# A change to a kernel

A Trainium2 kernel in raw Bass. Each change is traced through the code before it is run; then its result is given, and at the end why.

## The inputs

From the reference program:

~~~python
D_MODEL = 1024
BATCH = 1
SEQ = 512
DEPTH = 1
CTX_LEN = 256
GRID_W = 64
GDN_HEADS = 4
GDN_HEAD_DIM = 128
GDN_WIDTH = GDN_HEADS * GDN_HEAD_DIM
CONV_W = 5
CHUNK = 64
ROPE_BASE = 10000.0
NA_HEADS = 8
NA_HEAD_DIM = 64
NA_WIDTH = NA_HEADS * NA_HEAD_DIM
NA_ROWS = 8
NA_COLS = 16
MIX_WIDTH = GDN_WIDTH + NA_WIDTH
IN_COLS = 4 * GDN_WIDTH + 4 * GDN_HEADS + 3 * NA_WIDTH
N_EXPERTS = 16
CAPACITY_FACTOR = 2
D_EXPERT = 1024
EPS = 1e-6
DEPTH_2 = 2
N_META = 16
D_MIX = D_MODEL
D_POOL = D_MIX // 4
D_CONV = D_MIX // 4
D_RET = D_MIX - D_POOL - D_CONV
POOL_WINDOWS = (2, 4, 8, 16)
N_POOL_GROUPS = len(POOL_WINDOWS)
POOL_GROUP = D_POOL // N_POOL_GROUPS
CONV_WIDTH = 31
RET_HEADS = 4
RET_HEAD_DIM = D_RET // RET_HEADS
D_FF = ((8 * D_MODEL // 3 + 63) // 64) * 64
D_IN = D_POOL + 2 * D_CONV + 4 * D_RET
DEEPNORM_ALPHA = (2.0 * DEPTH_2) ** 0.25
DEEPNORM_BETA = (8.0 * DEPTH_2) ** -0.25
LN_EPS = 1e-5
_drawn_inputs = setup_inputs
def setup_inputs(seed=0):
    out = dict(first_inputs(seed))
    for name, value in second_inputs(seed + 1).items():
        if name != "x":
            out[name + "_2"] = value
    return out
def setup_inputs(seed=0):
    import zlib
    import numpy as np
    out = dict(_drawn_inputs(seed))
    spreads = {}
    factors = {'b_mod': 3.33,
     'norm_ffn': 2.715,
     'a_log': 3.447,
     'gdn_norm': 3.768,
     'na_rpb': 8.0,
     'pool_scale_2': 5.206,
     'conv_db_2': 8.0,
     'conv_ln_g_2': 6.159,
     'conv_ln_b_2': 8.0,
     'ret_gn_g_2': 5.336}
    for name, (base, spread) in spreads.items():
        noise = np.random.default_rng([zlib.crc32(name.encode()), seed]).standard_normal(out[name].shape)
        drawn = base * np.exp(spread * noise) if base else spread * noise
        out[name] = __import__('jax').numpy.asarray(drawn.astype(out[name].dtype))
    for name, factor in factors.items():
        out[name] = (out[name] * factor).astype(out[name].dtype)
    return out
~~~

## The kernel

This version passes the check below. Parts that the changes do not touch are left out, as marked.

~~~python
import numpy as np
import concourse.bass as bass
from concourse import mybir
from contextlib import ExitStack
F32 = mybir.dt.float32
F32R = mybir.dt.float32r
U32 = mybir.dt.uint32
ALU = mybir.AluOpType
ACT = mybir.ActivationFunctionType
AX = mybir.AxisListType
P = 128
D = 1024
DK = D // P
T, TC = 512, 256
TT, TCT, NT = T // P, TC // P, (T + TC) // P
HG, DH = 4, 128
# ... lines 17 to 27 left out
SLOT = 4096
# ... lines 29 to 31 left out
NL, NMETA = 2, 16
L = T + NMETA
LH = L // 2
# ... lines 35 to 41 left out
HALF = SLOT // 2
CW = 31
RH, RD = 4, 128
# ... lines 45 to 58 left out
def table1():
# ... lines 60 to 76 left out
    cos = np.concatenate([np.cos(row), np.cos(row), np.cos(col), np.cos(col)], -1)
    sin = np.concatenate([-np.sin(row), np.sin(row), -np.sin(col), np.sin(col)], -1)
# ... lines 79 to 114 left out
    out, at = {}, 0
# ... lines 116 to 121 left out
        self.arena, self.at, self.end, self.base = arena, start, end, base
# ... lines 123 to 132 left out
class PhaseSems:
# ... lines 134 to 139 left out
    def clear(self, sp):
        at = sorted(s.num for s in self.held)
        for i, n in enumerate(at):
            if not i or at[i - 1] != n - 1:
                first = n
            if i + 1 == len(at) or at[i + 1] != n + 1:
                sp.sem_clear(range(first, n + 1))
# ... lines 147 to 154 left out
def build(nc, A, out):
    with ExitStack() as ctx:
        def sem(name):
            return ctx.enter_context(nc.semaphore(name))
        TOTAL = 53100
        arena_at = -(-nc.sbuf_base // 32) * 32
        arena = nc.alloc_sbuf_tensor_at("arena", [P, TOTAL], F32, offset=arena_at)
        PS = ctx.enter_context(nc.psum_tensor("PS", [P, 8, 512], F32))
# ... lines 163 to 165 left out
        E = dict(nc=nc, A=A, out=out, sem=sem, arena=arena, PS=PS, slots=slots, arrived=arrived,
# ... lines 167 to 172 left out
        E["rows"] = nc.dram_tensor("mod_rows", (2, D), F32, kind="Internal").ap()
# ... lines 174 to 177 left out
def first_block(E):
    nc, A, arena, PS, slots = (E[k] for k in ("nc", "A", "arena", "PS", "slots"))
    sem = PhaseSems(nc)
# ... lines 181 to 184 left out
    B.at = RING * SLOT + HT_AT
    C = {k: tab[:, a:a + n] for k, (a, n) in o1.items()}
# ... lines 187 to 192 left out
    B.at = ht_at + DK * NT * P
# ... lines 194 to 222 left out
    S = Map(arena, RING1 * SLOT, RING * SLOT)
# ... lines 224 to 229 left out
    R = Map(arena, rest_at, E["TOTAL"])
# ... lines 231 to 233 left out
    part = Map(arena, rest_at + 2 * SLOT, E["TOTAL"]).take(2, 512)
# ... lines 235 to 249 left out
    OUTROW = [None, None, GT1, SH2, A2, GT2]
# ... lines 251 to 274 left out
    def part_of(j):
        return (part_late if j in (2, 3) else part)[:, j % 2, :]
    def mod_biased(dve, j, bank):
        dve.wait_ge(part_ps, j + 1)
        dve.wait_ge(bias_in, 32 * (j // 4 + 1))
        nc.vector.tensor_tensor(part_of(j), PS[:, bank, :], brow[:, j % 4, :], ALU.add).then_inc(part_sb, 1)
# ... lines 281 to 301 left out
    with nc.Block("modulate") as block:
# ... lines 303 to 320 left out
        def _(act):
# ... lines 322 to 327 left out
            nc.scalar.activation(cs, cv, ACT.Silu).then_inc(c_silu, 1)
# ... lines 329 to 409 left out
def attention(E, V):
    nc, A, arena, PS, slots = (E[k] for k in ("nc", "A", "arena", "PS", "slots"))
    sem = V["sem"]
    used, C, yT, sm = E["used"], V["C"], V["yT"], V["sm"]
# ... lines 414 to 416 left out
    R = Map(arena, V["rest_at"], E["TOTAL"])
# ... lines 418 to 421 left out
    S = Map(arena, V["ctx_at"] + SLOT, RING * SLOT)
# ... lines 423 to 439 left out
    OUTROW, part, part_late, sel, nffn, shT, a1T = (V[k] for k in ("OUTROW", "part", "part_late", "sel", "nffn", "shT", "a1T"))
# ... lines 441 to 488 left out
    with nc.Block("na_project") as block:
# ... lines 490 to 506 left out
        def _(pe):
            def mod_row(g):
                first, second = mod_step(g)
                if second is not None:
# ... lines 511 to 515 left out
                    nc.tensor.matmul(PS[:, 7, :], sel[:, 0, :], part[:, second % 2, :], start=True, stop=True).then_inc(mod_ps, 1)
            def mod_piece(g):
                first, second = mod_step(g)
# ... lines 519 to 597 left out
        def _(dve):
# ... lines 599 to 611 left out
            for g in range(len(groups)):
# ... lines 613 to 621 left out
                first, second = mod_step(g)
# ... lines 623 to 634 left out
                if first is not None:
                    if first >= M0 + 2:
                        dve.wait_ge(mod_ps, first - M0 - 1)
# ... lines 638 to 675 left out
    sem = attend_sem
# ... lines 677 to 695 left out
            V["sem"].clear(sp)
# ... lines 697 to 825 left out
    V["sem"].release()
# ... lines 827 to 832 left out
def delta_rule(E, V):
    nc, A, arena, PS, slots = (E[k] for k in ("nc", "A", "arena", "PS", "slots"))
    sem = PhaseSems(nc)
    used, C, yT, sm = E["used"], V["C"], V["yT"], V["sm"]
# ... lines 837 to 840 left out
    R = Map(arena, V["rest_at"], E["TOTAL"])
    ktok, qT, kT = R.take(NT, 512), R.take(HG, T), R.take(HG, NT * P)
    sq = R.take(2, 512)
    S = Map(arena, RING1 * SLOT, RING * SLOT)
# ... lines 845 to 863 left out
        sem(x) for x in ("tk_ps", "tk_sb", "sq_sb", "ss_sb", "nrm_ready", "nrm_sqrt", "tok_ready", "pad_zero"))
# ... lines 865 to 1078 left out
    with nc.Block("gdn_project") as block:
# ... lines 1080 to 1174 left out
        def _(act):
# ... lines 1176 to 1183 left out
            def evac_proj(lo, hi):
                for gi in range(lo, hi):
# ... lines 1186 to 1190 left out
                    if c == "gate":
                        nc.scalar.activation(by_column(gateT[:, m, :]), columns(PS[:, b, :]), ACT.Silu).then_inc(gp_sb, 1)
# ... lines 1193 to 1201 left out
            def silu(c, lo_m=0, hi_m=CHT):
                for m in range(lo_m, hi_m):
                    act.wait_ge(conv_done, CHT * cidx[c] + m + 1)
                    lo = 2 + TC if c == "q" else 0
                    nc.scalar.activation(acc[:, m, lo:], acc[:, m, lo:], ACT.Silu).then_inc(silu_done, 1)
# ... lines 1207 to 1265 left out
        def _(dve):
# ... lines 1267 to 1297 left out
            def rotated(x, lt):
                cos, sin = (heads(C[k], TT)[:, lt, :] for k in ("cos", "sin"))
# ... lines 1300 to 1648 left out
def experts(E, V):
    nc, A, arena, PS, slots = (E[k] for k in ("nc", "A", "arena", "PS", "slots"))
    sem = PhaseSems(nc)
    used, arrived, C, yT, sm = E["used"], E["arrived"], V["C"], V["yT"], V["sm"]
    GT1, A2, SH2, GT2 = V["GT1"], V["A2"], V["SH2"], V["GT2"]
    chunk_wait = V["chunk_wait"]
    R = Map(arena, V["rest_at"], E["TOTAL"])
# ... lines 1656 to 1661 left out
    S = Map(arena, -(-(RING * SLOT + sum(offsets(table1())[0]["fold"])) // 8) * 8, ht_end)
    pieces = [S.take(DK // 2, 512) for _ in range(3)] + [yT[:, 4:DK, :]]
    y_hi, y_lo = (rounded(f"out_y_{x}", S.at + (2 * i - 6) * HALF // 2, DK, 2 * P) for i, x in enumerate(("hi", "lo")))
# ... lines 1665 to 1700 left out
        sem(x) for x in ("ht_ps", "ht_sb", "lg_ps", "lg_ready", "aff_e", "aff_done", "aft_ps", "aft_sb", "code_done",
                         "ct_ps", "code_zero"))
    def load_expert_chunk(sp, n, s):
        sp.dma_start(slots[s], A["wts"][bass.ds(W1N + RING * n + s, 1), :, :].rearrange("a p n -> (a p) n")).then_inc(arrived[s], 16)
    with nc.Block("route") as block:
# ... lines 1706 to 1806 left out
        def _(act):
# ... lines 1808 to 1822 left out
            for hf in range(OUTC):
                for x in range(4):
                    nc.scalar.activation(out_part(out_hi[hf], x), out_raw(hf, x), ACT.Copy).then_inc(oh_a, 1)
                nc.scalar.activation(of_tile(y_hi, 1 - hf), of_tile(yT, 1 - hf), ACT.Copy).then_inc(yh_a, 1)
# ... lines 1827 to 1842 left out
        def _(dve):
# ... lines 1844 to 1867 left out
            def tile_low(t):
                dve.wait_ge(yh_a, 2 - t)
                nc.vector.tensor_tensor(of_tile(y_lo, t), of_tile(yT, t), of_tile(y_hi, t).bitcast(F32), ALU.subtract).then_inc(yl_v, 1)
# ... lines 1871 to 1928 left out
    tab2, res, lnin, fnw = E["tab2"], E["res"], E["lnin"], E["fnw"]
# ... lines 1930 to 1936 left out
    with nc.Block("experts") as block:
        @block.sync
        def _(sp):
# ... lines 1940 to 1970 left out
            sp.dma_start(res[:, :, 0:NMETA], A["meta"].rearrange("p (k n) -> p k n", k=DK)).then_inc(in_ld, 16)
# ... lines 1972 to 2070 left out
        def _(act):
# ... lines 2072 to 2074 left out
            def pair(i, last=False):
                for j in range(2):
                    (a, b), (c, d) = GATE[j], OWN[j]
                    for half in range(2):
                        act.wait_ge(gu_ps, 4 * i + (2 * j + half + 1))
                        nc.scalar.activation(hs[c:d, half * 512:(half + 1) * 512], PS[a:b, 2 + 2 * j + half, :],
                                             ACT.Silu).then_inc(hs_sb, 1)
# ... lines 2082 to 2193 left out
CSIZE, PIECES, FIRST_ITEM = [], [], []
# ... lines 2195 to 2197 left out
    at = 0
# ... lines 2199 to 2214 left out
for kind in ("ffn", "mixer", "ffn"):
# ... lines 2216 to 2232 left out
S_MIX = S_FFN
# ... lines 2234 to 2237 left out
PARS, NPAR = offsets({k: np.zeros((1, n)) for k, n in [
    ("ln_g", 24), ("ln_b", 24), ("pool_scale", 2), ("conv_db", 2), ("conv_g", 2), ("conv_b", 2), ("gn", 4), ("dw", 2 * CW),
    ("pool_w", 2 * P), ("pw", 2 * 256)]})
def second_block(E):
    nc, A, PS, arrived = (E[k] for k in ("nc", "A", "PS", "arrived"))
# ... lines 2243 to 2245 left out
    sem = E["sem"]
    o2, n2 = offsets(table2())
    B, tab, res, lnin = E["high_map"], E["tab2"], E["res"], E["lnin"]
    C = {k: tab[:, a:a + n] for k, (a, n) in o2.items()}
# ... lines 2250 to 2254 left out
    B.at = -(-B.at // 8) * 8
    h_at = B.at
    B.take(2, DK, L)
    h_hi, h_lo = f32r("h_hi", h_at, DK, L), f32r("h_lo", h_at + DK * L, DK, L)
    par = B.take(NPAR)
    pr = {k: par[:, a:a + n] for k, (a, n) in PARS.items()}
    B.at = -(-B.at // 8) * 8
# ... lines 2262 to 2270 left out
    QN = L // 4
# ... lines 2272 to 2281 left out
    qT, kT, sg, v = M3.take(RH, L), M3.take(RH, L), M3.take(RH, L), M3.take(5, 512)
    u = M3.take(2, CW - 1 + L)
    vsum = M3.take(20)
    acc, ropet, csq = (hT[:, 2 * i:2 * i + 2, :] for i in range(3))
    sT = [hT.rearrange("p a n -> p (a n)")[:, KEY_COL[-1] * i:KEY_COL[-1] * (i + 1)] for i in (1, 0)]
    sq2 = [win2[:, i, 0:L] for i in range(2)]
    y_hi, y_lo = h_hi, h_lo
    def halves(ap):
        return ap.rearrange("p (a n) -> p a n", a=2)
    def bank(b, h=None):
        return PS[:, b:b + 2, 0:LH] if h is None else PS[:, b + h, 0:LH]
    def final(l, w):
        return l == NL - 1 and w == 1
    def toks(ap, fin):
        return ap[:, NMETA:] if fin else halves(ap)
    def sums(b, fin):
        return PS[:, b, :] if fin else bank(b)
    def part(ap, h):
        return ap if h is None else ap[:, h * LH:(h + 1) * LH]
    class Sig:
        def __init__(self, name, per, first=0):
            self.sem, self.per, self.first = sem(name), per, first
        def wait(self, eng, l, n):
            eng.wait_ge(self.sem, n if l is None else l * self.per + (self.first + n))
    class LnSig:
        def __init__(self, name, per, first=None):
            self.per, self.sig = per, Sig(name, 3 * per, per if first is None else first)
            self.sem = self.sig.sem
        def wait(self, eng, l, uu, n):
            self.sig.wait(eng, l, n if l is None else uu * self.per + n)
# ... lines 2312 to 2314 left out
    NU_LN = len(UNITS)
# ... lines 2316 to 2332 left out
    def summed(eng, l, uu, m, h=None):
# ... lines 2334 to 2336 left out
        if uu == 1:
            wo_sb.wait(eng, l, n)
# ... lines 2339 to 2346 left out
    def quads(b, at, x, first, last, mean="mean_d", js=range(4)):
        for j in js:
            mm = nc.tensor.matmul(PS[32 * j:32 * j + 32, b, at:at + QN], C[mean][:, 0:32], x[:, j * QN:(j + 1) * QN], start=first, stop=last)
        return mm
    def spread_quads(b, q):
        for j in range(4):
            mm = nc.tensor.matmul(PS[:, b + j // 2, j % 2 * QN:(j % 2 + 1) * QN], C["pick"][:, j * P:(j + 1) * P], q, start=True, stop=True)
        return mm
    def spread_half(b, q, h):
        r = slice(64 * h, 64 * h + 64)
        for j in (2 * h, 2 * h + 1):
            mm = nc.tensor.matmul(PS[:, b, j % 2 * QN:(j % 2 + 1) * QN], C["pick"][r, j * P:(j + 1) * P], q[r, :], start=True, stop=True)
# ... lines 2359 to 2396 left out
        for kind, k in LN_WORK.get(at, ()):
# ... lines 2398 to 2434 left out
    def ln_dve(dve, l, uu, evacuate):
        def minus(k):
            return nc.vector.tensor_tensor(halves(res[:, k, :]), halves(res[:, k, :]), bank(C_BANK), ALU.subtract)
        def scaled(k):
            nc.vector.scalar_tensor_tensor(halves(res[:, k, :]), halves(res[:, k, :]), ln_gain(l, uu)[:, k:k + 1], bank(R_BANK),
                                           ALU.mult, ALU.mult).then_inc(ln_n.sem, 1)
        def half_minus(h, k):
            x = part(res[:, k, :], h)
            nc.vector.tensor_tensor(x, x, PS[:, E_BANK[h], 0:LH], ALU.subtract)
        def half_scaled(h, k):
            x = part(res[:, k, :], h)
            nc.vector.scalar_tensor_tensor(x, x, ln_gain(l, uu)[:, k:k + 1], PS[:, I_BANK[h], 0:LH], ALU.mult, ALU.mult).then_inc(ln_n.sem, 1)
        def variance(h):
            r = slice(64 * h, 64 * h + 64) if halved(l, uu) else slice(0, P)
# ... lines 2449 to 2452 left out
        def inverse(h):
            r = slice(64 * h, 64 * h + 64) if halved(l, uu) else slice(0, P)
            ln_r.wait(dve, l, uu, (h if halved(l, uu) else 0) + 1)
            nc.vector.reciprocal(vq[r, :], vq[r, :]).then_inc(ln_i.sem, 1)
        if l is None:
# ... lines 2458 to 2528 left out
    def ln_act(act, l, uu, split):
        shift = ln_shift(l, uu)
        def square(k, h=None):
            centred(act, l, uu, k, h)
            nc.scalar.activation(part(sqT[:, k, :], h), part(res[:, k, :], h), ACT.Square).then_inc(ln_q.sem, 1)
        def moments(h):
            r = slice(64 * h, 64 * h + 64) if halved(l, uu) else slice(0, P)
# ... lines 2536 to 2539 left out
        def root(h):
            r = slice(64 * h, 64 * h + 64) if halved(l, uu) else slice(0, P)
            ln_e.wait(act, l, uu, h + 1)
            nc.scalar.activation(vq[r, :], vq[r, :], ACT.Sqrt).then_inc(ln_r.sem, 1)
        def high_part(h, k):
            ln_n.wait(act, l, uu, h * DK + k + 1)
            nc.scalar.activation(part(h_hi[:, k, :], h), part(res[:, k, :], h), ACT.Identity, bias=shift[:, k:k + 1]).then_inc(ln_h.sem, 1)
        def full_copy(h, k):
            nc.scalar.activation(part(hT[:, k, :], h), part(res[:, k, :], h), ACT.Identity, bias=shift[:, k:k + 1]).then_inc(ln_f.sem, 1)
# ... lines 2549 to 2555 left out
        if last_norm(l, uu):
            for k in range(DK):
                ln_n.wait(act, l, uu, k + 1)
                nc.scalar.activation(hT[:, k, :], res[:, k, :], ACT.Identity, bias=shift[:, k:k + 1]).then_inc(ln_f.sem, 1)
# ... lines 2560 to 2562 left out
        if l is None:
# ... lines 2564 to 2604 left out
    def ln_pool(pool, l, uu, split):
        if last_norm(l, uu):
            return
        def low(h, k):
            ln_f.wait(pool, l, uu, h * DK + k + 1)
            nc.gpsimd.tensor_tensor(part(h_lo[:, k, :], h), part(hT[:, k, :], h), part(h_hi[:, k, :], h).bitcast(F32),
                                    ALU.subtract).then_inc(ln_lp.sem, 1)
        if l is not None:
            split(0)
            split(1)
        for k in range(DK):
            if l is not None and k == 3:
                split(2)
            low(0, k)
        if l is not None:
# ... lines 2620 to 2622 left out
    def scale_res(act, l, uu, ks=range(DK)):
        nc.scalar.drain()
        for k in ks:
            nc.scalar.activation(res[:, k, :], res[:, k, :], ACT.Identity, scale=ALPHA, bias=ashift[:, k:k + 1]).then_inc(ah_sb.sem, 1)
# ... lines 2627 to 2630 left out
    def landed(eng, l, c):
        eng.wait_ge(arrived[c % RAW], 16 * (base + c // RAW + 1) if l is None else
                    l * (16 * LAYC // RAW) + 16 * (base + c // RAW + 1))
    def piece(i):
        c, at, n, e, x = PIECES[i % NS]
        s = slice(e * ITEM, e * ITEM + n)
# ... lines 2637 to 2641 left out
    def split_act(act, l, i):
        if l == NL - 1 and i >= NS:
# ... lines 2644 to 2647 left out
        if occupant is not None and (l is not None or i > 3):
# ... lines 2649 to 2654 left out
    def split_pool(pool, l, i):
# ... lines 2656 to 2659 left out
        if i % NS in LAST_DOWN:
            n, r = (GROUPS[-1][1] - 1) * P, slice(P // 2, P)
# ... lines 2662 to 2675 left out
        c, at, _, _, _ = PIECES[FIRST_ITEM[f]]
# ... lines 2677 to 2695 left out
        nc.vector.tensor_tensor(a11, key_sum, a11, ALU.subtract).then_inc(ws_sb.sem, 1)
    def weight_sum_4(dve, l, f):
        _, (a11, a12, a21, a22) = blocks_of(l, f)
        low_done(dve, l, FIRST_ITEM[f] + 1)
        ws_sb.wait(dve, l, 4 * f + 3)
        nc.vector.tensor_tensor(a12, a12, a11, ALU.subtract).then_inc(ws_sb.sem, 1)
    LAST_DOWN = [w * S_FFN2 + S_FFN - DK + m for w in range(2) for m in range(DK)]
# ... lines 2703 to 2708 stand in the diff
            if fin:
                mm = nc.tensor.matmul(PS[:, b, :], w[wi], x[xi][:, NMETA:], **ends)
                continue
            for h in hs:
                mm = nc.tensor.matmul(bank(b, h), w[wi], halves(x[xi])[:, h, :], **ends)
        return mm
    STACKED = ((0, 0), (0, 1))
    def first_three(pe, l, uu, i, fin=False):
        def each(z, wi, h, x, first, last):
            if fin:
                lo, hi = max(h * LH, NMETA), (h + 1) * LH
                return nc.tensor.matmul(PS[:, 2 * z, lo - NMETA:hi - NMETA], wts[z][wi][:, k * P:(k + 1) * P], x[:, lo:hi], start=first, stop=last)
            return nc.tensor.matmul(bank(2 * z, h), wts[z][wi][:, k * P:(k + 1) * P], part(x, h), start=first, stop=last)
# ... lines 2722 to 2724 left out
        for kind, h, *at in FIRST_ORDER:
            if kind in ("hi", "lo"):
# ... lines 2727 to 2731 left out
                for z in zs:
                    if z not in wts:
                        wts[z] = weights(pe, l, i + z)
                    if kind == "hi":
                        for wi in range(2):
                            each(z, wi, h, h_hi[:, k, :], k == 0 and wi == 0, False)
                    else:
                        last = each(z, 0, h, h_lo[:, k, :], False, k == DK - 1)
                        if h and k == DK - 1:
                            ends.append(last)
            elif late and kind == "sums":
# ... lines 2743 to 2754 left out
    def tokens_of(h, fin):
        return slice(NMETA + h * (T // 2), NMETA + (h + 1) * (T // 2)) if fin else slice(h * LH, (h + 1) * LH)
    def width(fin):
        return T // 2 if fin else LH
    def in_hidden(x, fin):
        ks, h = {1: (0, 0), 3: (0, 1), 2: (4, 1), 4: (4, 0)}[x]
        return slice(ks, ks + 4), tokens_of(h, fin)
# ... lines 2762 to 2782 left out
    def hidden_sums_high(act, l, w, fin):
        for n, x in enumerate(SUM_ORDER):
            ks, ts = in_hidden(x, fin)
            ts_sb.wait(act, l, 4 * w + n + 1)
            at = ks.start
            for dst in sum_high(x, fin):
                m = dst.shape[1]
                last = nc.scalar.activation(dst, hT[:, at:at + m, ts], ACT.Copy)
                at += m
            last.then_inc(th_sb.sem, 1)
    def hidden_sums_low(dve, l, w, fin):
        for n, x in enumerate(SUM_ORDER):
            ks, ts = in_hidden(x, fin)
            th_sb.wait(dve, l, 4 * w + n + 1)
            at = ks.start
            for hi in sum_high(x, fin):
                m = hi.shape[1]
                last = nc.vector.tensor_tensor(t_lo[:, at:at + m, ts], hT[:, at:at + m, ts], hi.bitcast(F32), ALU.subtract)
                at += m
            last.then_inc(tl_sb.sem, 1)
    def seven_pe(pe, l, w, g, f0, f, fin):
# ... lines 2804 to 2813 left out
        for i, (b, of) in enumerate(((x, (0, 0)), (z, (4, 0)), (x, 2), (y, 3), (x, 1), (y, 4), (x, (4, 1)))):
# ... lines 2815 to 2818 left out
            wt = [v.rearrange("p (k n) -> p k n", n=P) for v in weights(pe, l, FIRST_ITEM[s] + i)]
            for k in range(4):
                if isinstance(of, tuple):
                    ts = tokens_of(of[1], fin)
                    xs = h_hi[:, of[0] + k, ts], h_lo[:, of[0] + k, ts]
                else:
                    ks, ts = in_hidden(of, fin)
                    xs = sum_high_of(of, k, fin), t_lo[:, ks.start + k, ts]
                for j, (wi, xi) in enumerate(((0, 0), (0, 1), (1, 0))):
                    last = nc.tensor.matmul(PS[:, b, 0:n], wt[wi][:, k, :], xs[xi], start=(i in (0, 1, 3) and k == 0 and j == 0),
                                            stop=(k == 3 and j == 2), skip_group_check=True)
            last.then_inc(sv_ps.sem, 1)
    def ffn_pe(pe, l, w):
        i = w * S_FFN2
        fin = final(l, w)
        for g, (f0, nf) in enumerate(GROUPS):
            d0 = w * DN + g * DK
            for f in range(f0, f0 + nf):
# ... lines 2837 to 2843 left out
                for z in range(2 if f < FT - 1 else 1):
                    if (f, z) < (1, 1):
                        continue
                    wt = [x.rearrange("p (k n) -> p k n", k=DK) for x in weights(pe, l, i + z)]
# ... lines 2848 to 2851 left out
                    for k in range(DK):
                        last = product(4 * (f % 2) + 2 * z, [x[:, k, :] for x in wt], (h_hi[:, k, :], h_lo[:, k, :]), k == 0, k == DK - 1, fin)
# ... lines 2854 to 2857 left out
            for m, h in units:
                wt = [x.rearrange("p (f n) -> p f n", f=nf, n=P) for x in weights(pe, l, i + m)]
# ... lines 2860 to 2863 left out
                if m == 0:
                    held = wt
                paired = m < 2 and not (ending and fin)
                for mm, f in [(m, f) for f in range(nf - paired)] + ([(0, nf - 1), (1, nf - 1)] if paired and m else []):
                    wm = held if mm == 0 else wt
                    if m == 0 and f == 0 and h is None:
# ... lines 2870 to 2873 left out
                    last = product(2 * (mm % apart), [x[:, f, :] for x in wm], (g_hi[:, f, :], g_lo[:, f, :]), f == 0, f == nf - 1, fin,
                                   range(2) if h is None else (h,), **(dict(pairs=STACKED) if f0 + f == FT - 1 else {}))
# ... lines 2876 to 2882 left out
    def ffn_act(act, l, w):
        i = w * S_FFN2
        fin = final(l, w)
# ... lines 2886 to 2889 left out
        def gate_copy(f, f0):
            g_sb.wait(act, l, w * FT + f + 1)
            src = g_full(f, f0) if f in F_SEVEN else gs[:, f % 2, :]
            nc.scalar.activation(toks(g_hi[:, f - f0, :], fin), toks(src, fin), ACT.Copy).then_inc(gh_sb.sem, 1)
# ... lines 2894 to 2897 left out
        def second_half_gate(f, f0):
            sv_ps.wait(act, l, 7 * seventh(w, f) + 7)
            nc.scalar.activation(g_full(f, f0)[:, tokens_of(1, fin)], PS[:, 4 * (f % 2), 0:width(fin)], ACT.Silu).then_inc(sl_sb.sem, 1)
        def seven(g, f0, nf, f):
# ... lines 2902 to 2930 left out
            kept(f, 4, gs[:, 1, LH:LH + width(fin)], 1)
# ... lines 2932 to 2934 left out
            nc.scalar.activation(g_full(f, f0)[:, h0], g_full(f, f0)[:, h0], ACT.Silu)
# ... lines 2936 to 2943 left out
        for g, (f0, nf) in enumerate(GROUPS):
            for f in range(f0, f0 + nf):
# ... lines 2946 to 2963 left out
                if f < FT - 1:
                    nc.scalar.activation(toks(gs[:, f % 2, :], fin), sums(4 * (f % 2), fin), ACT.Silu).then_inc(sl_sb.sem, 1)
                else:
                    nc.scalar.activation(toks(gs[64:128, f % 2, :], fin), sums(4, fin)[0:64], ACT.Silu).then_inc(sl_sb.sem, 1)
# ... lines 2968 to 2988 left out
    def ffn_dve(dve, l, w):
        fin = final(l, w)
# ... lines 2991 to 2994 left out
        def gate_low(f, f0):
            gh_sb.wait(dve, l, w * FT + f + 1)
            src = g_full(f, f0) if f in F_SEVEN else gs[:, f % 2, :]
            nc.vector.tensor_tensor(toks(g_lo[:, f - f0, :], fin), toks(src, fin), toks(g_hi[:, f - f0, :].bitcast(F32), fin), ALU.subtract).then_inc(gl_sb.sem, 1)
        def gated(f, f0):
            sl_sb.wait(dve, l, w * FT + f + 1)
            c21_sb.wait(dve, l, seventh(w, f) + 1)
            nc.vector.tensor_tensor(toks(g_full(f, f0), fin), toks(g_full(f, f0), fin), toks(gs[:, 0, :], fin), ALU.mult).then_inc(g_sb.sem, 1)
        def seven(f0, nf, f):
# ... lines 3004 to 3027 left out
            nc.vector.tensor_tensor(gs[:, 0, h1], gs[:, 0, h1], gs[:, 1, LH:LH + wide], ALU.add)
# ... lines 3029 to 3035 left out
        for g, (f0, nf) in enumerate(GROUPS):
            for f in range(f0, f0 + nf):
# ... lines 3038 to 3055 left out
                if f < FT - 1:
                    nc.vector.tensor_tensor(toks(x, fin), toks(x, fin), sums(4 * (f % 2) + 2, fin), ALU.mult).then_inc(g_sb.sem, 1)
                else:
                    nc.vector.tensor_tensor(toks(x[0:64], fin), toks(x[64:128], fin), sums(4, fin)[64:128], ALU.mult)
                    nc.vector.drain()
                    nc.vector.tensor_tensor(toks(x[64:128], fin), toks(x[64:128], fin), sums(4, fin)[64:128], ALU.mult).then_inc(g_sb.sem, 1)
                if f != 2:
                    gate_low(f, f0)
            def evacuate(m, h=None, apart=4):
                if g == 0:
                    ah_sb.wait(dve, l, 2 * w * DK + m + 1)
                dn_ps.wait(dve, l, w * DN + g * DK + (m if h is None else UNITS.index((m, h))) + 1)
                if h is not None:
                    x = part(res[:, m, :], h)
                    nc.vector.scalar_tensor_tensor(x, bank(2 * (m % apart), h), 0.5, x, ALU.mult, ALU.add).then_inc(dn_sb.sem, 1)
                    return
                nc.vector.scalar_tensor_tensor(toks(res[:, m, :], fin), sums(2 * (m % apart), fin), 0.5, toks(res[:, m, :], fin),
# ... lines 3073 to 3101 left out
    def conv_acc(t):
        return PS[:, 4 + 2 * t:6 + 2 * t, 0:LH]
# ... lines 3104 to 3111 left out
    NU = len(units)
    u_ps, u_a, u_v = Sig("u_ps", NU), Sig("u_a", count["a"]), Sig("u_v", count["v"])
    def made(eng, l, kind, t):
        u_ps.wait(eng, l, place[kind, t] + 1)
    def taken(eng, l, kind, t):
        e, n = done[place[kind, t]]
        (u_a if e == "a" else u_v).wait(eng, l, n)
# ... lines 3119 to 3122 left out
    gq_sb, gv_ps, ge, gr, gi, gb_ps, gz, gy_sb = (Sig(x, RH) for x in (
        "gq_sb", "gv_ps", "ge", "gr", "gi", "gb_ps", "gz", "gy_sb"))
    vc_sb = Sig("vc_sb", 10)
    wo_ps, wo_sb = Sig("wo_ps", NU_LN), Sig("wo_sb", NU_LN)
    yh_sb, yl_p, yl_v = Sig("yh_sb", DK), Sig("yl_p", DK - 1), Sig("yl_v", 1)
    S_OUT = S_MIX + len(in_pieces)
    xz_sb = Sig("xz_sb", 1)
    par_in = Sig("par_in", 16)
    SPLIT = NMETA + 2 * P
    KEYS = [[(0, SPLIT, L, 0), (3, SEEN_AT[3], L, 256)], [(1, SEEN_AT[1], L, 0)], [(2, SEEN_AT[2], L, 0), (4, SEEN_AT[4], L, 320)], [(0, 0, SPLIT, 0)]]
    ymix = [yp[:, 0, :], yp[:, 1, :], u[:, 0, 0:L], u[:, 1, 0:L]] + [qT[:, h, :] for h in range(RH)]
    mstat = [mrs[:, i * QN:(i + 1) * QN] for i in range(3)]
    GN_BANK = [6, 2, 6, 2]
    OUT_BANK = [0, 4] + [0, 2] * 3
# ... lines 3137 to 3151 left out
    def mix_pe(pe, l):
        for w, (kind, t, _) in enumerate(units):
# ... lines 3154 to 3160 left out
            if (kind, t) in where:
                i, j = where[kind, t]
                if j == 0 and kind != "xp":
                    wt = weights(pe, l, S_MIX + i)
# ... lines 3165 to 3168 left out
            if kind == "pool":
                yp_sb.wait(pe, l, t + 1)
                for h in range(2):
                    last = nc.tensor.matmul(bank(b, h), pr["pool_w"][:, t * P:(t + 1) * P], halves(yp[:, t, :])[:, h, :], start=True, stop=True)
            elif kind == "cm":
                for x in range(2):
                    ac_sb.wait(pe, l, x + 1)
                    for h in range(2):
                        last = nc.tensor.matmul(bank(b, h), C["mean_c"], halves(acc[:, x, :])[:, h, :], start=(x == 0), stop=(x == 1))
# ... lines 3178 to 3184 left out
            elif kind == "pw":
                pw = pr["pw"].rearrange("p (k n) -> p k n", k=2)
                for x in range(2):
                    cs_sb.wait(pe, l, x + 1)
                    for h in range(2):
                        last = nc.tensor.matmul(bank(b, h), pw[:, x, t * P:(t + 1) * P], halves(acc[:, x, :])[:, h, :], start=(x == 0), stop=(x == 1))
            elif kind == "v":
                s = KEY_AT[t % 5]
                for k in range(DK):
                    for n, (wi, xi) in enumerate([(0, 0), (1, 0), (0, 1)]):
                        last = nc.tensor.matmul(PS[:, b, 0:256], (h_hi, h_lo)[xi][:, k, s:s + P],
                                                wt[wi].rearrange("p (k n) -> p k n", k=DK)[:, k, :],
                                                start=(k == 0 and n == 0), stop=(k == DK - 1 and n == 2))
# ... lines 3198 to 3204 stand in the diff
            for g, parts in enumerate(KEYS):
                if h:
                    st_sb.wait(pe, l, 4 * (h - 1) + g + 1)
                else:
                    taken(pe, l, *(("pw", 1), ("pool", 0))[g // 2])
                for i, lo, hi, c in parts:
                    s = KEY_AT[i]
                    last = nc.tensor.matmul(PS[:, g, c:c + hi - lo], kT[:, h, s:s + P], qT[:, h, lo:hi], start=True, stop=True)
                last.then_inc(st_ps.sem, 1)
        def values(h):
# ... lines 3215 to 3221 left out
            for hf in range(2):
                lo, hi = hf * LH, (hf + 1) * LH
                parts = [i for i, s in enumerate(SEEN_AT) if s < hi]
                for i in parts:
                    a = max(SEEN_AT[i], lo)
                    c = KEY_COL[i] + a - SEEN_AT[i]
                    last = nc.tensor.matmul(PS[:, 4 + hf, a - lo:LH], v[:, i, h * P:(h + 1) * P], sT[h % 2][:, c:c + hi - a],
# ... lines 3229 to 3236 left out
            gi.wait(pe, l, h + 1)
            spread_quads(GN_BANK[h], mstat[h % 2]).then_inc(gb_ps.sem, 1)
        def out_part(m, ks):
            wt = [x.rearrange("p (m k n) -> p m k n", m=2, k=DK)[:, m % 2] for x in weights(pe, l, S_OUT + m // 2)]
            for k in ks:
                if m < 2:
                    if k < DK - 1:
# ... lines 3244 to 3250 stand in the diff
        values(0)
        scores(2)
        taken(pe, l, "pw", 0)
        values(1)
        group_var(0)
        scores(3)
        group_spread(0)
# ... lines 3258 to 3273 left out
        for k in (6, 7):
            for m in range(2):
                last = out_part(m, (k,))
                if k == 7:
                    last.then_inc(wo_ps.sem, 1)
        for m, h in UNITS[2:]:
            wo_sb.wait(pe, l, UNITS.index((m - 2, h)) + 1 if (m - 2, h) in UNITS else m - 1)
# ... lines 3281 to 3288 stand in the diff
        scale_res(act, l, 0)
        nc.scalar.drain()
        xz_sb.wait(act, l, 1)
        for w, (kind, t, e) in enumerate(units):
            if (kind, t) in where:
                i, j = where[kind, t]
                if i == 0:
# ... lines 3296 to 3300 left out
            if (kind, t) == ("g", 0):
                for x in range(2):
                    cv_sb.wait(act, l, x + 1)
                    nc.scalar.activation(halves(acc[:, x, :]), conv_acc(x), ACT.Copy).then_inc(ac_sb.sem, 1)
# ... lines 3305 to 3311 left out
            elif kind == "cb":
                for x in range(2):
                    cn_sb.wait(act, l, x + 1)
                    nc.scalar.activation(acc[:, x, :], acc[:, x, :], ACT.Silu, scale=pr["conv_g"][:, x:x + 1], bias=pr["conv_b"][:, x:x + 1]).then_inc(cs_sb.sem, 1)
            if e != "a":
                continue
            made(act, l, kind, t)
            if kind == "xp":
                nc.scalar.activation(halves(xp[:, t, 16:]), bank(b), ACT.Copy).then_inc(u_a.sem, 1)
# ... lines 3321 to 3327 stand in the diff
                    nc.scalar.activation(v[:, t % 5, at:at + P], PS[:, b, P * x:P * x + P], ACT.Copy,
                                         accum_out=vsum[:, 2 * t + x:2 * t + x + 1])
                nc.scalar.drain().then_inc(u_a.sem, 1)
            elif kind == "pw":
                nc.scalar.activation(halves(u[:, t, 0:L]), bank(b), ACT.Copy).then_inc(u_a.sem, 1)
            else:
                nc.scalar.activation(halves(yp[:, t, :]), bank(b), ACT.Copy, scale=pr["pool_scale"][:, t:t + 1]).then_inc(u_a.sem, 1)
        def head_out(h):
# ... lines 3336 to 3338 left out
            nc.scalar.activation(halves(sq2[h % 2]), PS[:, 4:6, 0:LH], ACT.Square).then_inc(gq_sb.sem, 1)
            nc.scalar.activation(halves(qT[:, h, :]), PS[:, 4:6, 0:LH], ACT.Copy).then_inc(ro_sb.sem, 1)
# ... lines 3341 to 3343 left out
        def mixed_hi(k):
            if k >= 4:
                gy_sb.wait(act, l, k - 3)
            nc.scalar.activation(y_hi[:, k, :], ymix[k], ACT.Copy).then_inc(yh_sb.sem, 1)
# ... lines 3348 to 3364 left out
    def mix_pool(pool, l):
# ... lines 3366 to 3371 left out
        for i in range(8):
            rope_s.wait(pool, l, i + 1)
            x = (kT if i % 2 else qT)[:, i // 2, :]
            nc.gpsimd.tensor_tensor(x, x, ropet[:, i % 2, :], ALU.add).then_inc(kq_sb.sem, 1)
            if i % 2:
                split_pool(pool, l, S_MIX + 8 + i // 2)
        for t in range(2):
# ... lines 3379 to 3381 left out
            for step in range(2 if t == 0 else 4):
                nc.gpsimd.tensor_tensor(dst[:, 2 * sh:], src[:, 2 * sh:], src[:, sh:544 - sh], ALU.add)
                nc.gpsimd.drain()
                src, sh, dst = dst, 2 * sh, (r if dst is s else s)
# ... lines 3386 to 3393 left out
        def mixed_lo(k):
            yh_sb.wait(pool, l, k + 1)
            nc.gpsimd.tensor_tensor(y_lo[:, k, :], ymix[k], y_hi[:, k, :].bitcast(F32), ALU.subtract).then_inc(yl_p.sem, 1)
# ... lines 3397 to 3405 left out
    def mix_dve(dve, l):
        taps = [(0, w) for w in range(10)] + [(t, w + 10 - 10 * t) for w in range(21) for t in range(2)] + [(1, w) for w in range(21, CW)]
        def convolve(n):
            for _ in range(n):
# ... lines 3410 to 3412 left out
                k = pr["dw"][:, t * CW + w:t * CW + w + 1]
                src = halves(u[:, t, w:w + L])
                if w == 0:
                    last = nc.vector.tensor_scalar(conv_acc(t), src, k, pr["conv_db"][:, t:t + 1], ALU.mult, ALU.add)
# ... lines 3417 to 3420 left out
        def gated(t):
            taken(dve, l, "cg", t)
            nc.vector.tensor_tensor(halves(u[:, t, CW - 1:]), halves(acc[:, t, :]), bank(unit_bank("ca", t)), ALU.mult).then_inc(u_v.sem, 1)
# ... lines 3424 to 3429 left out
        xz_sb.wait(dve, l, 1)
        gated(0)
        convolve(10)
        gated(1)
        for i in range(8):
            kind = "qk"[i % 2]
            b = unit_bank(kind, i // 2)
# ... lines 3437 to 3446 stand in the diff
        convolve(len(taps))
        for t in range(10):
            value_centre(t)
        b = unit_bank("cm", 0)
        nc.vector.drain()
        made(dve, l, "cm", 0)
        for t in range(2):
            nc.vector.tensor_tensor(halves(acc[:, t, :]), halves(acc[:, t, :]), bank(b), ALU.subtract).then_inc(cc_sb.sem, 1)
# ... lines 3455 to 3461 left out
        for t in range(2):
            nc.vector.tensor_tensor(halves(acc[:, t, :]), halves(acc[:, t, :]), bank(b), ALU.mult).then_inc(cn_sb.sem, 1)
        nc.vector.drain().then_inc(u_v.sem, 1)
        def decayed(h, groups):
            span = L + P // 2 - NMETA
# ... lines 3467 to 3469 left out
            for g in groups:
                st_ps.wait(dve, l, 4 * h + g + 1)
                for i, lo, hi, c in KEYS[g]:
                    at, y = KEY_COL[i] + lo - SEEN_AT[i], lo - (SEEN_AT[i] if i else NMETA - P // 2)
# ... lines 3474 to 3476 left out
        def group_eps(h):
            gv_ps.wait(dve, l, h + 1)
            nc.vector.tensor_scalar(mstat[h % 2], PS[:, GN_BANK[h], 0:QN], LN_EPS, None, ALU.add).then_inc(ge.sem, 1)
        def group_inverse(h):
            gr.wait(dve, l, h + 1)
            nc.vector.reciprocal(mstat[h % 2], mstat[h % 2]).then_inc(gi.sem, 1)
        def group_scale(h):
            gb_ps.wait(dve, l, h + 1)
            nc.vector.tensor_tensor(halves(qT[:, h, :]), halves(qT[:, h, :]), bank(GN_BANK[h]), ALU.mult).then_inc(gz.sem, 1)
            nc.vector.drain()
            nc.vector.scalar_tensor_tensor(qT[:, h, :], qT[:, h, :], pr["gn"][:, h:h + 1], sg[:, h, :], ALU.mult, ALU.mult).then_inc(gy_sb.sem, 1)
        kq_sb.wait(dve, l, 2 * RH)
        decayed(0, range(4))
        decayed(1, range(4))
        decayed(2, range(4))
        group_eps(0)
        decayed(3, range(2))
        group_inverse(0)
        decayed(3, range(2, 4))
        group_scale(0)
        group_eps(1)
# ... lines 3498 to 3500 left out
        group_inverse(2)
        group_eps(3)
        group_scale(2)
        group_inverse(3)
        group_scale(3)
        yh_sb.wait(dve, l, DK)
        nc.vector.tensor_tensor(y_lo[:, DK - 1, :], ymix[DK - 1], y_hi[:, DK - 1, :].bitcast(F32), ALU.subtract).then_inc(yl_v.sem, 1)
# ... lines 3508 to 3518 stand in the diff
    def turned(t, k, b):
        s = NMETA + t * P
        return nc.tensor.transpose(PS[:, b + t, k % 4 * P:(k % 4 + 1) * P], hT[:, k, s:s + P], C["ident"])
    def out_rows(act, t):
        act.wait_ge(fo_ps, t + 1)
        nc.scalar.activation(ot[:, t, 0:512], PS[:, t, :], ACT.Copy).then_inc(fo_a, 1)
    with nc.Block("layers") as block:
        @block.sync
        def _(sp):
            for n in range(RAW, NL * LAYC):
# ... lines 3529 to 3542 left out
        def _(pe):
            for at in LN_WORK:
                ln_pe(pe, None, 0, at)
            for l in range(NL):
# ... lines 3547 to 3550 left out
            ln_pe(pe, NL - 1, 2, "end")
            for k in range(4):
                ln_f.wait(pe, NL - 1, 2, k + 1)
# ... lines 3554 to 3557 left out
            ln_n.wait(pe, NL - 1, 2, DK)
            for k in range(4, DK):
                ln_f.wait(pe, NL - 1, 2, k + 1)
# ... lines 3561 to 3565 left out
        def _(act):
# ... lines 3567 to 3569 left out
            for l in range(NL):
                ffn_act(act, l, 0)
                par_in.wait(act, l, 16)
                for uu, first in enumerate((S_MIX, S_FFN2, NS)):
                    ln_act(act, l, uu, lambda z: split_act(act, l, first + z))
# ... lines 3575 to 3582 left out
        def _(pool):
# ... lines 3584 to 3586 left out
            for l in range(NL):
# ... lines 3588 to 3594 left out
        def _(dve):
            ln_dve(dve, None, 0, None)
            for l in range(NL):
# ... lines 3598 to 3605 left out
def lay_out_rest(f, w):
# ... lines 3607 to 3610 left out
    for i in range(NE // 2):
        b = W1N + 2 * RING * i
        for j in range(2):
            for half in range(2):
                both = [cols(f[name][0, 2 * i + j], half * 512, 512) for name in ("w_gate", "w_up")]
                down = cols(f["w_down"][0, 2 * i + j], half * 512, 512)
                for x in range(2):
                    rows = slice(4 * x, 4 * x + 4)
# ... lines 3619 to 3622 left out
    for l in range(NL):
        at = W1N + WEN + LAYC * l
        for kind, name in enumerate(("ffn1", "ffn2")):
# ... lines 3626 to 3642 left out
        wi = f["w_in_2"][l]
        ca, cg, qc, kc, gc = 256, 512, 768, 1280, 2304
        w[b, :, :2 * D] = tile_list(wi, [0, P])
        w[b + 1] = tile_list(wi, [ca, cg, ca + P, cg + P])
        for j in range(2):
            w[b + 2 + j] = tile_list(wi, [x + (2 * j + t) * P for t in range(2) for x in (qc, kc)])
        w[b + 4] = np.concatenate([cols(wi, 1792 + 256 * j, 256).reshape(P, HALF) for j in range(2)], 1)
        w[b + 5] = tile_list(wi, [gc + t * P for t in range(4)])
        for j in range(2):
            w[b + 6 + j] = tiles(f["w_out_2"][l], j * 512, 4).reshape(P, SLOT)
def lay_out_second(f, a):
# ... lines 3654 to 3656 left out
    a["meta"] = f["meta_2"].reshape(NMETA, DK, P).transpose(2, 1, 0).reshape(P, DK * NMETA)
    rows = []
    for l in range(NL):
# ... lines 3660 to 3669 left out
def lay_out(I):
    f = {k: np.asarray(v) for k, v in I.items()}
    w = np.zeros((W1N + WEN + NL * LAYC, P, SLOT), np.float32)
# ... lines 3673 to 3700 left out
        at = toe[:, :, NCOL * t:NCOL * (t + 1), KCOL[t]:KCOL[t] + KEYS // ROWS][:, rel]
# ... lines 3702 to 3724 left out
~~~

## The check

Each version is built for the chip and then run in the instruction-level simulator with its race detector on. The run must end, and the outputs must be finite and agree with the reference within bounds. A version can fail by a data race, a semaphore race, a deadlock, NaN or inf, wrong values, a read of memory that it has not written, or a refusal by the build. The simulator fills memory that was never written with NaN and refuses most reads of bytes that still belong to an earlier tile. The race detector takes semaphore waits and drains, with what follows from them, as order. Queue order serves between TensorE's matmuls and transposes, except in the row-tile case below; on another engine it does not order a compute instruction's write after an earlier compute instruction's read, whatever the distance. It also counts as data races, when nothing orders them, two engines on one PSUM bank and 32-partition quadrant, reads included; two matmuls from different row tiles of one tiling mode into one bank and quadrant; and two Pool instructions in which different Q7 cores both read or both write the same 16 partitions, the cores being counted from each operand's start partition. A wait on an engine's compute instruction covers its earlier compute instructions. Most reads of SBUF or PSUM bytes last written under another tensor's name are refused, padding included.

## Change 1, to the kernel above

~~~diff
--- before.py
+++ after.py
@@ -2703,6 +2703,15 @@
     def weights(pe, l, i):
         low_done(pe, l, i)
         return piece(i)[2:]
+    def last_layer(l):
+        return l == NL - 1
+    def half_tokens(h, fin):
+        return slice(NMETA if fin and h == 0 else h * LH, (h + 1) * LH)
+    def half_product(b, w, x, h, first, last):
+        ts = half_tokens(h, True)
+        for i, (wi, xi) in enumerate(((0, 0), (0, 1), (1, 0))):
+            mm = nc.tensor.matmul(PS[:, b + h, ts.start - h * LH:LH], w[wi], x[xi][:, ts], start=(first and i == 0), stop=(last and i == 2))
+        return mm
     def product(b, w, x, first, last, fin=False, hs=range(2), pairs=((0, 0), (0, 1), (1, 0))):
         for i, (wi, xi) in enumerate(pairs):
             ends = dict(start=(first and i == 0), stop=(last and i == len(pairs) - 1))
@@ -3198,7 +3207,7 @@
             else:
                 for k in range(DK):
                     at = j * D + k * P
-                    last = product(b, [x[:, at:at + P] for x in wt], (h_hi[:, k, :], h_lo[:, k, :]), k == 0, k == DK - 1)
+                    last = product(b, [x[:, at:at + P] for x in wt], (h_hi[:, k, :], h_lo[:, k, :]), k == 0, k == DK - 1, fin=last_layer(l) and kind in ("q", "g"))
             last.then_inc(u_ps.sem, 1)
         def scores(h):
             kq_sb.wait(pe, l, 2 * h + 2)
@@ -3244,7 +3253,7 @@
                         yl_p.wait(pe, l, k + 1)
                     else:
                         yl_v.wait(pe, l, 1)
-                last = product(OUT_BANK[m], [x[:, k, :] for x in wt], (y_hi[:, k, :], y_lo[:, k, :]), k == 0, k == DK - 1)
+                last = product(OUT_BANK[m], [x[:, k, :] for x in wt], (y_hi[:, k, :], y_lo[:, k, :]), k == 0, k == DK - 1, fin=last_layer(l))
             return last
         scores(0)
         scores(1)
@@ -3281,8 +3290,11 @@
             j, part_of = (S_OUT + 1, m % 2) if m < 4 else (S_OUT + m - 2, 0)
             wt = [x.rearrange("p (m k n) -> p m k n", k=DK, n=P) for x in weights(pe, l, j)]
             for k in range(DK):
-                last = product(OUT_BANK[m], [x[:, part_of, k, :] for x in wt], (y_hi[:, k, :], y_lo[:, k, :]), k == 0, k == DK - 1, False,
-                               range(2) if h is None else (h,))
+                ws, ys = [x[:, part_of, k, :] for x in wt], (y_hi[:, k, :], y_lo[:, k, :])
+                if last_layer(l) and h is not None:
+                    last = half_product(OUT_BANK[m], ws, ys, h, k == 0, k == DK - 1)
+                else:
+                    last = product(OUT_BANK[m], ws, ys, k == 0, k == DK - 1, last_layer(l), range(2) if h is None else (h,))
                 ln_half_pe(pe, l, 1, HOOKS.get((m, h, k), ()))
             last.then_inc(wo_ps.sem, 1)
     def mix_act(act, l):
@@ -3321,7 +3333,7 @@
             elif kind == "cg":
                 nc.scalar.activation(halves(acc[:, t, :]), bank(b), ACT.Sigmoid).then_inc(u_a.sem, 1)
             elif kind == "g":
-                nc.scalar.activation(halves(sg[:, t, :]), bank(b), ACT.Silu).then_inc(u_a.sem, 1)
+                nc.scalar.activation(toks(sg[:, t, :], last_layer(l)), sums(b, last_layer(l)), ACT.Silu).then_inc(u_a.sem, 1)
             elif kind == "v":
                 for x in range(2):
                     at = 256 * (t // 5) + P * x
@@ -3437,10 +3449,10 @@
             made(dve, l, kind, i // 2)
             if i >= 2:
                 kq_sb.wait(dve, l, i - 1)
-            x = (kT if i % 2 else qT)[:, i // 2, :]
-            nc.vector.tensor_tensor(halves(x), bank(b), halves(C["cos"]), ALU.mult)
-            nc.vector.tensor_tensor(halves(ropet[0:64, i % 2, :]), PS[64:128, b:b + 2, 0:LH], halves(C["sin"][64:128, :]), ALU.mult)
-            nc.vector.tensor_tensor(halves(ropet[64:128, i % 2, :]), PS[0:64, b:b + 2, 0:LH], halves(C["sin"][0:64, :]), ALU.mult)
+            x, fin = (kT if i % 2 else qT)[:, i // 2, :], last_layer(l) and kind == "q"
+            nc.vector.tensor_tensor(toks(x, fin), sums(b, fin), toks(C["cos"], fin), ALU.mult)
+            nc.vector.tensor_tensor(toks(ropet[0:64, i % 2, :], fin), sums(b, fin)[64:128], toks(C["sin"][64:128, :], fin), ALU.mult)
+            nc.vector.tensor_tensor(toks(ropet[64:128, i % 2, :], fin), sums(b, fin)[0:64], toks(C["sin"][0:64, :], fin), ALU.mult)
             nc.vector.drain().then_inc(rope_s.sem, 1)
             nc.vector.drain().then_inc(u_v.sem, 1)
             convolve(4)
@@ -3508,11 +3520,14 @@
         def evacuate(m, h=None):
             wo_ps.wait(dve, l, UNITS.index((m, h)) + 1)
             ah_sb.wait(dve, l, DK + m + 1)
+            fin = last_layer(l)
             if h is None:
-                nc.vector.tensor_tensor(halves(res[:, m, :]), halves(res[:, m, :]), bank(OUT_BANK[m]), ALU.add).then_inc(wo_sb.sem, 1)
+                x = toks(res[:, m, :], fin)
+                nc.vector.tensor_tensor(x, x, sums(OUT_BANK[m], fin), ALU.add).then_inc(wo_sb.sem, 1)
             else:
-                x = part(res[:, m, :], h)
-                nc.vector.tensor_tensor(x, x, bank(OUT_BANK[m], h), ALU.add).then_inc(wo_sb.sem, 1)
+                ts = half_tokens(h, fin)
+                x = res[:, m, ts]
+                nc.vector.tensor_tensor(x, x, PS[:, OUT_BANK[m] + h, ts.start - h * LH:LH], ALU.add).then_inc(wo_sb.sem, 1)
         ln_dve(dve, l, 1, evacuate)
     fo_ps, fo_a, fo_v, stored = sem("fo_ps"), sem("fo_a"), sem("fo_v"), sem("stored")
     ot = Map(high, g_at, E["TOTAL"], HIGH).take(TT, D)
~~~

### Trace

1. Hunks in order.
   - `last_layer`, `half_tokens` and `half_product` are new. The last writes `PS[:, b + h, ...]`.
   - `mix_pe`: "q" and "g" products get `fin` in layer 1, so only bank b is used, with 512 columns.
   - `out_part` gets `fin` in layer 1.
   - The later output units use `half_product`, or `product` with `fin`.
   - `mix_act`: `sg` is written through `toks`/`sums`.
   - `mix_dve` rope: `qT` and `ropet[:, 0, :]` are written through `toks`.
   - `evacuate`: `res` is updated only from token 16 up.
   - No semaphore count changes.

2. Numbers: L = 512 + 16 = 528, LH = 264, QN = 132, NL = 2. For `fin`, `toks(ap)` is `ap[:, 16:]`, 512 columns, and `sums(b)` is `PS[:, b, :]`, 512 fp32, which is exactly one 2 KiB bank. The Trainium skill's PSUM page limits one matmul output to one bank, so 512 is legal. `product` with `fin` issues 3 matmuls per k instead of 6, and the `continue` leaves `mm` set, so `last.then_inc` still has its instruction.

3. Does `half_product` agree with its reader? For h = 0, ts = 16:264, giving PSUM columns 16:264 of bank b. For h = 1, ts = 264:528, giving columns 0:264 of bank b+1. `evacuate` reads `PS[:, OUT_BANK[m] + h, ts.start - h * LH:LH]` against `res[:, m, ts]`: 248 and 264 columns, the same ones. The start flag falls at k = 0, i = 0 and the stop at k = 7, i = 2. The pair order is that of `product`. This agrees.

4. Do whole units agree? PE writes `PS[:, OUT_BANK[m], :]` from `y_hi[:, k, 16:]`, and DVE reads `sums(OUT_BANK[m], fin)` into `toks(res[:, m, :], fin)`. Both are 512 wide in bank b. A bank that also took columns 264 to 511 could only meet another user of the same bank. The scores already spread over banks 0 to 3, and `start` clears the whole bank's bits in any case, so widening inside the bank changes no clearing. The unit schedule between lines 3258 and 3273 is left out.

5. Does `res[:, m, 0:16]` remain usable? `scale_res` in layer 1 writes the full row, and `evacuate` waits `ah_sb`. Columns 0:16 therefore hold the scaled residual without the mixer's addition. They are finite, and the norm treats tokens separately: `quads` and `spread_quads` move columns without mixing them. The final FFN takes `x[xi][:, NMETA:]`, and `tokens_of` starts at 16. No output depends on these columns. A reader that waits on `wo_sb` also inherits DVE's wait on `ah_sb`, so ordering holds.

6. Rope writes, layer 1, i = 0: `toks(x, fin)` is `qT[:, 0, 16:]`. The two cross-half products write `ropet[0:64, 0, 16:]` and `ropet[64:128, 0, 16:]`. Operand widths are all 512 and partition halves are as before, with one PSUM input each. For i = 1 ("k") `fin` is false, so `kT` and `ropet[:, 1, :]` are written in full. i = 6 repeats i = 0 with head 3. These operands are legal.

7. Who then reads columns 0:16 of `qT`? `mix_pool` is unchanged: `nc.gpsimd.tensor_tensor(x, x, ropet[:, i % 2, :], ALU.add)` with `x = (kT if i % 2 else qT)[:, i // 2, :]`. That covers all 528 columns. In layer 1 at i = 0 it reads `qT[:, 0, 0:16]` and `ropet[:, 0, 0:16]`, which this layer's rope no longer writes. Scores then read them as well: KEYS group 3 is `(0, 0, SPLIT, 0)`, queries 0 to 272.

8. What do the `ropet` bytes hold? `ropet` is `hT[:, 2:4, :]`, and `full_copy` writes `part(hT[:, k, :], h)` for k = 2 under `hT`'s name. Pool's `low` already waited `ln_f`. That half is written, finite and ordered.

9. What do the `qT` bytes hold at layer 1? If nothing used them since layer 0, they hold layer 0's mixed output, finite, and the garbage for queries 0 to 15 dies at `NMETA:`. Between the two mixers, however, lie layer 0's second FFN and layer 1's first FFN, both not `final`, with `g_hi` and `g_lo` written in full width through `toks(..., False)`. The reads `g_hi[:, f - f0, :].bitcast(F32)` show that these are float32r tensors, as `h_hi, h_lo = f32r("h_hi", ...)` are, so they have names of their own.

10. Does `M3` share bytes with them? `qT, kT, sg, v` need 3 × 4 × 528 + 2560 = 8896 floats. The map lines 2272 to 2281 are left out, so the address is not on the page. Signs of sharing are printed. `acc`, `ropet`, `csq` and `sT` are squeezed into `hT`. `y_hi, y_lo = h_hi, h_lo` reuses the norm's buffers. `ot` is laid over `g_at`. The mixer's and the FFN's buffers are not live together, and a separate 8896-float region would be unlike everything around it. Overlap is therefore strongly suggested but not proven.

11. With overlap, Pool's first layer-1 read of `qT[:, 0, 0:16]` meets bytes last written under a `g_` name, which the check refuses. Before the change the DVE multiply wrote all 528 columns first, so the old read was covered.

12. The same question for `sg`: `mix_act` writes only `sg[:, t, 16:]` in layer 1, while `group_scale` reads `sg[:, h, :]` in full. Columns 0:16 of four more rows depend on the same left-out map. Eight 16-column strips in all, four in `qT` and four in `sg`, must escape the FFN's renamed tensors for the version to run.

13. Could the remaining path fail otherwise? With finite strips, scores, values, the per-token group norm and `y_lo` stay finite. Keys and values use full `kT` and `v`, so tokens from 16 up attend to correct meta keys. Semaphore increments are unchanged: `u_a`, `u_v`, `rope_s`, `wo_ps` and `wo_sb` each fire once per unit as before.

14. Weighing: the arithmetic and the waits hold, and the change would give right values if the strips were plain arena bytes. The riskiest accesses are Pool's full-row read of `qT` and DVE's full-row read of `sg`, neither of which is closed by a printed write in layer 1. The forecast is a refused read of another tensor's data at the first layer-1 query addition. A pass stays possible if `M3` lies clear of `g_hi` and `g_lo`.

Verdict before the run: it reads memory that it has not written, or goes out of bounds (chance of passing: 34 in 100).

### Result

The version read memory that it had not written, or went out of bounds.

~~~text
RuntimeError: Attempt to read data for sbuf tensor high_51 (id: 8) accessed memory that's potentially conflicting with
  - g_hi_8912 (line 2253, 
~~~

## Trying a fix

Step 11 found this: the layer-1 read of `qT` columns 0 to 15, likely in the arena tensor `high_51`, meets bytes last written under `g_hi_8912`. Step 12 names the same slip for `sg`. `qT` needs a finite fill because the scores read it; `sg` needs only a narrower read.

~~~diff
--- before.py
+++ after.py
@@ -3451,4 +3451,6 @@
                 kq_sb.wait(dve, l, i - 1)
             x, fin = (kT if i % 2 else qT)[:, i // 2, :], last_layer(l) and kind == "q"
+            if fin:
+                nc.vector.memset(x[:, 0:NMETA], 0.0)
             nc.vector.tensor_tensor(toks(x, fin), sums(b, fin), toks(C["cos"], fin), ALU.mult)
             nc.vector.tensor_tensor(toks(ropet[0:64, i % 2, :], fin), sums(b, fin)[64:128], toks(C["sin"][64:128, :], fin), ALU.mult)
@@ -3497,5 +3499,6 @@
             nc.vector.tensor_tensor(halves(qT[:, h, :]), halves(qT[:, h, :]), bank(GN_BANK[h]), ALU.mult).then_inc(gz.sem, 1)
             nc.vector.drain()
-            nc.vector.scalar_tensor_tensor(qT[:, h, :], qT[:, h, :], pr["gn"][:, h:h + 1], sg[:, h, :], ALU.mult, ALU.mult).then_inc(gy_sb.sem, 1)
+            fin = last_layer(l)
+            nc.vector.scalar_tensor_tensor(toks(qT[:, h, :], fin), toks(qT[:, h, :], fin), pr["gn"][:, h:h + 1], toks(sg[:, h, :], fin), ALU.mult, ALU.mult).then_inc(gy_sb.sem, 1)
         kq_sb.wait(dve, l, 2 * RH)
         decayed(0, range(4))
~~~

The fill precedes the drain that raises `rope_s`, so Pool and then the scores read written bytes; `ropet[:, 0, 0:16]` keeps finite `hT` data. `group_scale` no longer reads the unwritten `sg` strip, while `head_out` has rewritten `qT` in full. No count or space total changes. The remaining risk is a reader in a left-out line, or a bank conflict that the first stop hid. Chance of passing: 80 in 100.

The patched version passed the check.

The pass confirms that the two hunks together are enough; it does not show which strip raised the message, and neither hunk ran alone. The patched version was not run on a chip. The patch cures the fault and keeps every narrowed product. It gives up a little: DVE writes one 16-column fill per head in layer 1. Pool still adds the stale `ropet[:, 0, 0:16]`, finite by step 8, into queries that no output uses.

## Why change 1 failed

The rule comes from the check: most reads of bytes last written under another tensor's name are refused until the bytes are written under the reader's own. Before the change, DVE's full-width multiply into `qT` and ACT's full-width `Silu` into `sg` did that in each layer, ahead of Pool's add and of `group_scale`. The message does not name the reading instruction; Pool's first layer-1 add is the likely one, since `group_scale` comes later.

By the code a chip would likely lose nothing: the strips hold finite old values, queries stay separate by column, and the output takes tokens from `NMETA` on. The patch therefore mends reads of bytes that `qT` and `sg` had not written, not a result that a chip would likely get wrong. Not run.

The trace in hindsight. The forecast of the outcome was right; that the first layer-1 query addition was the refused read is not confirmed. Steps 7, 9 and 11 decided it: the full-row Pool read, the FFN writes in between, and the refusal by name. Steps 10 and 11 rested on the left-out `M3` map, which step 10 admitted was "strongly suggested but not proven"; the message settles that the high map and `g_hi` share bytes, though not at which row. The second suspect, the read of the `sg` strip in step 12, is absent from the patched version, which reads only the columns of `sg` that it wrote in layer 1. The pass also supports steps 3, 4 and 5 on the narrowed output units and `res`.

To carry over. When a change narrows a write to the tokens that matter, list every later reader of the skipped columns on every engine, and check that those columns were written at all, and last under the reader's own tensor's name.
